# A change to a kernel

A Trainium2 kernel in raw Bass. Each change is traced through the code before it is run; then its result is given, and at the end why.

## The inputs

From the reference program:

~~~python
D_MODEL = 2048
BATCH = 1
SEQ = 256
DEPTH = 2
HEAD_DIM = 128
H_FOX = 6
H_DSA = 6
H_MEM = 4
D_FOX = H_FOX * HEAD_DIM
D_DSA = H_DSA * HEAD_DIM
D_MEMG = H_MEM * HEAD_DIM
D_MIX = D_FOX + D_DSA + D_MEMG
IDX_HEADS = 16
IDX_DIM = 64
INDEX_TOPK = 256
N_MEM = 256
Q_BLOCK = 128
ROPE_THETA = 10000.0
LN_EPS = 1e-5
ALPHA = (2 * DEPTH) ** 0.25
BETA = (8 * DEPTH) ** -0.25
NEG = -1e30
SPLITS = (
    D_FOX, D_FOX, D_FOX, D_FOX, H_FOX,
    D_DSA, D_DSA, D_DSA, D_DSA,
    IDX_HEADS * IDX_DIM, IDX_DIM, IDX_HEADS,
    D_MEMG, D_MEMG,
)
N_IN = sum(SPLITS)
DEPTH_2 = 1
N_ATTN_HEADS = 8
ATTN_WIDTH = N_ATTN_HEADS * HEAD_DIM
CONV_CHANNELS = D_MODEL - ATTN_WIDTH
CONV_GROUPS = 8
MIX_WIDTH = ATTN_WIDTH + CONV_CHANNELS
IN_COLS = 3 * ATTN_WIDTH + 2 * CONV_CHANNELS
MOBA_BLOCK = 256
MOBA_TOPK = 3
Q_CHUNK = 64
CONV_WIDTH = 31
D_FF = 4 * D_MODEL
RMS_EPS = 1e-6
_drawn_inputs = setup_inputs
def setup_inputs(seed=0):
    out = dict(first_inputs(seed))
    for name, value in second_inputs(seed + 1).items():
        if name != "x":
            out[name + "_2"] = value
    return out
def setup_inputs(seed=0):
    import zlib
    import numpy as np
    out = dict(_drawn_inputs(seed))
    spreads = {}
    factors = {'mem': 3.115,
     'w_mem_kv': 3.066,
     'g_mix_pre_2': 3.09,
     'b_glu_2': 3.892,
     'ln_conv_g_2': 40.175,
     'ln_conv_b_2': 37.521,
     'g_mix_post_2': 10.23,
     'g_ffn_pre_2': 35.426,
     'g_ffn_post_2': 56.217,
     'b_dw_2': 6.479}
    for name, (base, spread) in spreads.items():
        noise = np.random.default_rng([zlib.crc32(name.encode()), seed]).standard_normal(out[name].shape)
        drawn = base * np.exp(spread * noise) if base else spread * noise
        out[name] = __import__('jax').numpy.asarray(drawn.astype(out[name].dtype))
    for name, factor in factors.items():
        out[name] = (out[name] * factor).astype(out[name].dtype)
    return out
~~~

## The kernel

This version passes the check below. Parts that the changes do not touch are left out, as marked.

~~~python
from contextlib import ExitStack
import numpy as np
import concourse.bass as bass
from concourse import mybir
F32 = mybir.dt.float32
F32R = mybir.dt.float32r
ACT = mybir.ActivationFunctionType
ALU = mybir.AluOpType
AXX = mybir.AxisListType.X
P = 128
S = 256
ST = S // P
D = 2048
KT = D // P
DEPTH = 2
HD = 128
HF, HS, HM = 6, 6, 4
IH, IDIM = 16, 64
TOPK = min(256, S // 4)
H2 = 8
CONV = 1024
TAPS = 31
# ... lines 23 to 26 left out
SCALE = HD ** -0.5
# ... lines 28 to 32 left out
CW = 512
# ... lines 34 to 36 left out
NAR = IDIM + IH + HF
COLS = [(0, 512), (512, 512), (1024, 512), (1536, 256), (1792, 256)]
NC = len(COLS)
FCOLS = [(512 * n, 512) for n in range(4)]
NF = len(FCOLS)
class Chunk:
    def __init__(self, name, w, col, width, nk, flipped, row0, kt0, n):
        self.name, self.w, self.col, self.width, self.nk, self.flipped = name, w, col, width, nk, flipped
        self.row0, self.kt0, self.n = row0, kt0, n
        self.acc, self.blocks = None, []
        self.order = list(range(n))
def plan(a):
    by, chunk_at, accs = {}, {}, []
    def chunk(key, w, col, width=CW, flipped=False, nk=None, row0=0, kt0=0, kts=KT):
        nk = nk or 2 * CW // width
# ... lines 52 to 67 left out
        add(key, w, col, width=256, flipped=True)
# ... lines 69 to 95 left out
        for n, (col, width) in enumerate(COLS):
# ... lines 97 to 115 left out
    for n, (col, width) in enumerate(COLS):
        add(("ob", n), w, col, width=width, nk=2, row0=768, kt0=6, kts=10)
    for q in range(NQ):
        f1 = [("f1", q, j) for j in range(8)]
# ... lines 120 to 124 left out
        for n, (col, width) in enumerate(FCOLS):
# ... lines 126 to 128 left out
BLOCK2, BLOCK2_SLOTS = LAYER0 + DEPTH * LAYER_SLOTS, 117
FF0, FF_SLOTS = BLOCK2 + BLOCK2_SLOTS, 64
SCORES = {t: ("fox", h) for h, t in enumerate((40, 42, 48, 50, 56, 58))}
SCORES |= {64 + 2 * h: ("mem", h) for h in range(HM)}
SCORES |= {t: ("dsa", h) for h, t in enumerate((113, 115, 120, 122, 128, 130))}
SCORES2 = {58 + 8 * (h // 2) + 2 * (h % 2): ("ali", h) for h in range(H2)}
# ... lines 135 to 138 left out
def job_no(l, kind, h):
    return {"fox": 16 * l + h, "mem": 16 * l + HF + h, "dsa": 16 * l + HM + HF + h, "ali": 32 + h}[kind]
# ... lines 141 to 143 left out
    at, out = 0, {}
# ... lines 145 to 152 left out
def build(nc, a, out):
    by, chunk_at, acc_users = plan(a)
    with ExitStack() as ctx:
        def sb(name, shape, dt=F32):
            return ctx.enter_context(nc.sbuf_tensor(name, shape, dt))
        def sem(name):
            return ctx.enter_context(nc.semaphore(name))
# ... lines 160 to 163 left out
        xh, xl = xhl[:, :, 0], xhl[:, :, 1]
# ... lines 165 to 171 left out
        cb = sb("cb", [P, 4, CW])
# ... lines 173 to 180 left out
        tb = ctx.enter_context(nc.psum_tensor("tb", [P, 2, 512], F32))
        sbank = ctx.enter_context(nc.psum_tensor("sbank", [P, 512], F32))
        obank = ctx.enter_context(nc.psum_tensor("obank", [P, 512], F32))
# ... lines 184 to 193 left out
        def pair(v):
            return v.rearrange("p (h n) -> p h n", h=2)
# ... lines 196 to 198 left out
        def param(name, i, n=1):
            at = PARAM[name][0] + i
            return params[:, at:at + n]
# ... lines 202 to 214 left out
        q2T, k2T, v2 = cut(work, 0, H2, S), cut(work, 2048, H2, S), cut(work, 4096, ST, 1024)
# ... lines 216 to 218 left out
        mixed = [cut(work, 6144, ST, CW), cut(work, 7168, ST, CW), cut(work, 0, ST, CW), cut(work, 2048, ST, CW)]
        def mixed_cols(cols):
            col, width = cols
            return mixed[col // CW][:, :, col % CW:col % CW + width]
        rowp, rowf = cut(work, 4096, D), cut(work, 10480, D)
# ... lines 224 to 246 left out
        var, std, rstd, nt = (vec(k, 2) for k in ("var", "std", "rstd", "nt"))
        rstd2, rstdm, rstd3, rstd4, sq3, nmr = (vec(k, 2) for k in ("rstd2", "rstdm", "rstd3", "rstd4", "sq3", "nmr"))
        ssq = vec("ssq", 2 * NC).rearrange("p (s c) -> p s c", s=ST)
        fz, fe, fl, logf, cum = (vec(k, 12).rearrange("p (s h) -> p s h", s=ST) for k in ("fz", "fe", "fl", "logf", "cum"))
        wi = vec("wi", 32).rearrange("p (s h) -> p s h", s=ST)
        top8 = vec("top8", 16).rearrange("p (s k) -> p s k", s=ST)
        gb, bb = vec("gb", KT), vec("bb", KT)
        warm = vec("warm", 1)
        names = """ident_landed tables_landed rows_landed rowp_landed rowf_landed high_ready low_ready block_used
            s_full o_full m_ready e_ready r_ready p_ready pt_ready y_ready yhi_ready yt_ready kq_ready
            v_ready g_ready rot_ready nar_ready flog_in flog_e flog_ln logf_ready wi_ready warm_done ikt_ready slope_ready cross_ready folded
# ... lines 258 to 264 stand in the diff
         logf_ready, wi_ready, warm_done, ikt_ready, slope_ready, cross_ready, folded, cum_ready, decay_ready, rel_ready, rel_used,
# ... lines 266 to 272 stand in the diff
        t_no, s_no, o_no = {}, {}, {}
        def t_wait(eng, key):
            bank, n = t_no[key]
            eng.wait_ge(t_full[bank], n + 1)
            return tb[:, bank, :]
        def accs(c):
            b = 2 * (c.acc % 2)
            return acc[:, b:b + 2, 0:256 if c.width == 256 else CW]
# ... lines 281 to 296 left out
        def last_sides(block, side, g0, n, blocks=LEAD):
# ... lines 298 to 302 left out
        for g, (c, _) in chunk_at.items():
            landed[g] = landed.get(g - RING, 0) + (32 if c.name[0] == "nar" else 16)
# ... lines 305 to 308 left out
        def gates_out(l, kind, m):
            return 8 * l + {"mem": 0, "fox": 2, "dsa": 5}[kind] + m + 1
        def turned(k):
            return 10 * k[1] + {"iq": 1, "dq": 5, "dk": 6}[k[0]] + (1 if k[0] == "iq" else 2) * k[2]
# ... lines 313 to 319 stand in the diff
            return 10 + 2 * k[1] + 2 if k[0] == "v2" else 2 + 4 * k[1] + 2 * (k[0] == "dv") + k[2] + 1
        def ends(b, *kinds):
            c = chunk_at.get(b - 1, (None, 0))[0]
            return c.name if c and c.blocks[-1] == b - 1 and c.name[0] in kinds else None
        def index_shape(f):
            return (0, P, range(8 * f, 8 * f + 8)) if f < 2 else (1, S, range(4 * (f - 2), 4 * (f - 2) + 4))
        pool_blocks = [[LAYER0 + LAYER_SLOTS * l + b for b in range(40, 134) if b % 2] for l in range(DEPTH)]
        pool_blocks.append([BLOCK2 + b for b in range(18, 84)])
        by_pool = [g for blocks in pool_blocks for g in blocks]
        def low_taken(eng, g):
            if g in by_pool:
                eng.wait_ge(low_pool, by_pool.index(g) + 1)
            else:
                eng.wait_ge(low_ready, g + 1 - sum(p < g for p in by_pool))
        def low_part(eng, g, ready):
            eng.wait_ge(high_ready, g + 1)
            eng.tensor_tensor(part(low, g), part(raw, g), part(high, g).bitcast(F32), ALU.subtract).then_inc(ready, 1)
        block = ctx.enter_context(nc.Block())
        @block.tensor
        def _(pe):
            t_keys, s_keys, o_keys = [[], []], [], []
            def t_released(key):
                k = key[0]
                if k == "memT":
                    pe.wait_ge(xt_ready, key[1] + 1)
# ... lines 345 to 350 stand in the diff
                elif k == "N":
                    l, h = key[1:]
                    pe.wait_ge(decay_ready, HF * l + h + 1)
                elif k == "P":
                    pe.wait_ge(pt_ready, key[1] + 1)
                elif k == "nar":
                    pe.wait_ge(wi_ready, key[1] + 1)
                elif k == "cum":
                    pe.wait_ge(cum_ready, key[1] + 1)
# ... lines 360 to 368 left out
            def t_end(ins, key):
                ins.then_inc(t_full[t_no[key][0]], 1)
# ... lines 371 to 401 left out
            def acc_released(c):
# ... lines 403 to 409 left out
                elif k[0] in ("mg", "fg", "dg"):
                    pe.wait_ge(g_ready, gates_out(k[1], {"m": "mem", "f": "fox", "d": "dsa"}[k[0][0]], k[2]))
# ... lines 412 to 421 left out
                elif k[0] == "f1":
                    pe.wait_ge(relu_ready, 8 * k[1] + k[2] + 1)
                else:
                    pe.wait_ge(sum_ready, sums(*k))
            def transpose_unit(key, src, first):
                t = t_begin(key)
                for dt in range(2):
                    for s in range(ST):
                        ins = pe.transpose(t[:, dt * S + s * P:dt * S + s * P + P],
                                           src[:, s, first + dt * P:first + dt * P + P], ident)
                t_end(ins, key)
            def operands_ready(c, i):
                k, first = c.name, c.nk * i // 2 + c.nk // 2
# ... lines 435 to 445 stand in the diff
                    pe.wait_ge(yt_ready, 16 * k[1] + HF + HM + (2 * i - 4 if 3 <= i < 6 else 0))
                elif k[0] == "oa":
                    pe.wait_ge(yt_ready, 32 + 2 * i + 2)
                elif k[0] == "ob" and i == 0:
                    pe.wait_ge(yt_ready, 32 + H2)
                elif k[0] == "ob":
                    pe.wait_ge(ct_ready, i)
                elif k[0] == "f2":
                    pe.wait_ge(yt_ready, 40 + 8 * k[1] + i + 1)
            def weight_block(g, rows=(0, 1), between=None):
                c, i = chunk_at[g]
                k = c.name
                if k[0] == "nar":
                    outs = [sbank[0:NAR, 0:S]]
                    if i == 0:
                        s_begin(k)
                else:
                    outs = [accs(c)[:, s, :] for s in range(2)]
                    if i == 0 and c.acc >= 2:
                        acc_released(acc_users[c.acc - 2])
                vhs, vls, both = (yh, yl, yhl) if k[0] in ("mk", "mv", "o", "oa", "ob", "f2") else (xh, xl, None)
# ... lines 467 to 475 stand in the diff
                        if k[0] == "nar":
                            pe.matmul(outs[s], wh[:, t, at], vh, start=first, stop=False)
                            ins = pe.matmul(outs[s], wh[:, t, at], vl, start=False, stop=last)
# ... lines 479 to 488 stand in the diff
                        last = stop and t == c.nk - 1
                        at = slice(s * P, min(s * P + P, c.width if c.flipped else S))
                        vh = vhs[:, kt, :]
                        if k[0] == "nar":
                            ins = pe.matmul(outs[s], wl[:, t, at], vh, start=False, stop=last)
                        elif c.flipped:
                            ins = pe.matmul(acc[:, 2 * (c.acc % 2) + s, S:2 * S], wl[:, t, at], vh, start=False, stop=last)
# ... lines 496 to 502 stand in the diff
                    ins = with_high(False, g == c.blocks[-1])
                else:
                    with_high(g == c.blocks[0], False)
                    if between:
                        prob_transposes(*between)
                    ins = with_low(g == c.blocks[-1])
                if 1 in rows:
                    ins.then_inc(block_used, 1)
                elif g == c.blocks[-1]:
                    ins.then_inc(rows_half, 1)
# ... lines 513 to 537 left out
            def prob_transposes(l, kind, h):
# ... lines 539 to 541 left out
                blocks = [(0, 0), (1, 0), (0, 1), (1, 1)] if kind == "mem" else [(0, 0), (1, 0), (1, 1)]
# ... lines 543 to 545 left out
            def values(l, kind, h):
# ... lines 547 to 551 left out
                elif kind == "ali":
                    pe.wait_ge(v_ready, values_out(("v2", h // 4)))
# ... lines 554 to 570 left out
            def job_between(l, b, table):
                return (l, *table[b - 4]) if b - 4 in table else None
# ... lines 573 to 585 left out
            def spin(last_job, count):
                pe.wait_ge(m_ready, last_job + 1)
                for _ in range(count):
                    pe.matmul(sbank[:, 0:S], xh[:, 0, 0:P], xh[:, 0, :], start=True, stop=True)
# ... lines 590 to 595 left out
            for b in range(LAYER0):
# ... lines 597 to 599 left out
                weight_block(b)
                if 8 <= b < 24 and b % 2 == 1:
                    u = (b - 8) // 2
                    pe.wait_ge(x_landed[u // 2], 16)
                    transpose_unit(("xT", u), x, 256 * u)
            pe.wait_ge(tables_landed, 32)
# ... lines 606 to 615 stand in the diff
                        for s in range(ST):
                            ins = pe.transpose(t[:, s * P:s * P + NAR], y[0:NAR, 1, s * P:s * P + P],
                                               ident[0:NAR, 0:NAR])
                        t_end(ins, ("nar", l))
# ... lines 620 to 622 left out
                        pe.matmul(t[:, 0:HF], tri, logf[:, 0, :], start=True, stop=True)
                        pe.matmul(t[:, HF:2 * HF], ones, logf[:, 0, :], start=True, stop=False)
                        ins = pe.matmul(t[:, HF:2 * HF], tri, logf[:, 1, :], start=False, stop=True)
                        t_end(ins, ("cum", l))
# ... lines 627 to 641 stand in the diff
                    for s in range(ST):
                        ins = pe.matmul(t[:, s * P:s * P + P], rstd2[:, s:s + 1].broadcast_to([P, P]), ident,
                                        start=True, stop=True)
                    t_end(ins, ("rT",))
                attention(0, b, SCORES2)
# ... lines 647 to 652 left out
                if b == VAR_AT:
                    pe.wait_ge(csq_ready, 1)
                    s_begin(("cvar",))
                    for ct in range(8):
# ... lines 657 to 668 stand in the diff
                    weight_block(FF0 + b)
            for s in range(ST):
                for b in range(NQ * FF_SLOTS - 4, NQ * FF_SLOTS):
                    weight_block(FF0 + b, (s,))
        @block.scalar
        def _(act):
            def round_block(g):
# ... lines 676 to 678 left out
                act.activation(part(high, g), part(raw, g), ACT.Copy).then_inc(high_ready, 1)
            def unit_high(key, dst):
                t = t_wait(act, key)
                act.activation(dst, pair(t), ACT.Copy).then_inc(hi_ready, 1)
            def acc_done(c):
                if c.flipped:
                    act.wait_ge(folded, flip_no(c) + 1)
                else:
                    act.wait_ge(block_used, c.blocks[-1] + 1)
            def cross_out(name):
                c = by[name]
                n = flip_no(c)
                act.wait_ge(block_used, c.blocks[-1] + 1)
                if flips.index(c):
                    act.wait_ge(folded, n)
                act.activation(cross, crosses(c), ACT.Copy).then_inc(cross_ready, 1)
            def exps(l, kind, h):
                j = job_no(l, kind, h)
                act.wait_ge(m_ready, j + 1)
                if kind == "mem" and j >= 2:
                    t_wait(act, ("P", j - 2))
                for s in range(ST):
                    n = S if (kind == "mem" or s) else P
                    src = sbank[:, s * S:s * S + n] if kind == "mem" else sc[:, j % 2, s, 0:n]
# ... lines 703 to 714 left out
            def prob_copy(l, kind, h):
                j = job_no(l, kind, h)
                t = t_wait(act, ("P", j))
# ... lines 718 to 720 left out
                act.activation(pt[:, j % 2, 0:n], t[:, 0:n], ACT.Copy).then_inc(pt_ready, 1)
            def y_high(l, kind, h):
                j = job_no(l, kind, h)
                if kind == "ali":
                    act.wait_ge(o_full, o_no[("job", j)] + 1)
                    src = obank[:, 0:S]
                else:
                    act.wait_ge(y_ready, j + 1)
                    src = y[:, j % 2, :]
                act.activation(yh[:, tile_of(kind, h), :], src, ACT.Copy).then_inc(yhi_ready, 1)
            def slopes(h):
                act.wait_ge(m_ready, job_no(0, "ali", h))
                act.activation(nfox, dist, ACT.Copy, scale=2.0 ** (-8.0 * (h + 1) / H2)).then_inc(slope_ready, 1)
# ... lines 734 to 750 left out
            n_sq = [0]
            def squares(src, c, rows=(0, 1)):
                for s in rows:
                    if n_sq[0]:
                        act.wait_ge(sq_ready, n_sq[0])
                    act.activation(junk[:, 0:src.shape[-1]], src[:, s, :], ACT.Square, accum_out=ssq[:, s, c:c + 1]).then_inc(sq_ready, 1)
                    n_sq[0] += 1
            def copied_out(name):
# ... lines 759 to 761 left out
                if k == "mv":
                    act.activation(vm[l], accs(c), ACT.Copy).then_inc(v_ready, 1)
                elif k in ("fv", "dv"):
                    if name == ("dv", l, 0):
                        act.wait_ge(o_full, o_no[("job", job_no(l, "fox", HF - 1))] + 1)
                    at = CW * name[2]
                    act.activation(vN[:, :, at:at + c.width], accs(c), ACT.Copy).then_inc(v_ready, 1)
                elif k in ("mk", "fq", "fk", "mq"):
                    dst = {"mk": kmT[l], "fq": qT, "fk": kT, "mq": mqT}[k][:, 2 * name[2]:2 * name[2] + 2, :]
                    scale = SCALE if k in ("fq", "mq") else 1.0
                    act.activation(dst, accs(c), ACT.Copy, scale=scale).then_inc(kq_ready, 1)
                else:
                    if k == "dg":
                        act.wait_ge(y_ready, job_no(l, "fox", HF - 1) + 1)
# ... lines 776 to 793 left out
            for l in range(DEPTH):
                g0 = LAYER0 + LAYER_SLOTS * l
                def layer_side(b, l=l, g0=g0):
# ... lines 797 to 805 left out
                    if b == 10:
                        act.wait_ge(block_used, by[("nar", l)].blocks[-1] + 1)
                        act.activation(y[0:NAR, 1, :], sbank[0:NAR, 0:S], ACT.Copy).then_inc(nar_ready, 1)
                    if b == 11:
# ... lines 810 to 812 left out
                        act.activation(fl, fe, ACT.Ln, bias=1.0).then_inc(flog_ln, 1)
                    if b == 150:
                        root_ahead()
                    if IDX_AT <= b < IDX_AT + 6:
                        f = b - IDX_AT
                        n = 6 * l + f
                        if n >= 2:
                            act.wait_ge(rel_used, n - 1)
# ... lines 821 to 848 stand in the diff
                if b - 4 in SCORES2:
                    prob_copy(0, *SCORES2[b - 4])
                new = ends(BLOCK2 + b, "val", "gt", "q2", "k2")
                if new:
                    cross_out(new)
                name = ends(BLOCK2 + b, "v2") or ends(BLOCK2 + b - 1, "gt")
                if b in (4, 5, 7, 8):
                    c = (4, 5, 7, 8).index(b)
# ... lines 857 to 860 left out
                if name and name[0] == "v2":
                    m = name[1]
                    acc_done(by[name])
                    act.activation(v2[:, :, CW * m:CW * m + CW], accs(by[name]), ACT.Copy).then_inc(vraw_ready, 1)
                if b in (19, 33):
# ... lines 866 to 868 left out
                    for s in range(ST):
                        v = v2[:, s, CW * m:CW * m + CW]
                        act.activation(v, v, ACT.Copy, scale=rstd2[:, s:s + 1]).then_inc(v_ready, 1)
# ... lines 872 to 885 left out
                if SILU_AT <= b < SILU_AT + 4:
                    u = b - SILU_AT
                    act.wait_ge(cn_ready, u + 1)
                    for ct in (2 * u, 2 * u + 1):
                        act.activation(cv[:, ct, :], cv[:, ct, :], ACT.Silu, bias=param("cb", ct),
                                       scale=param("cg", ct)).then_inc(silu_ready, 1)
                    act.wait_ge(silu_ready, 2 * u + 2)
                    act.activation(yh[:, 8 + 2 * u:8 + 2 * u + 2, :], cv[:, 2 * u:2 * u + 2, :],
                                   ACT.Copy).then_inc(ch_ready, 1)
# ... lines 895 to 902 left out
            act.wait_ge(sum_ready, sums("ob", NC - 1))
# ... lines 904 to 906 left out
            for u in range(8):
                t = t_wait(act, ("h2T", u))
                for dt in range(2):
                    kt = 2 * u + dt
                    ins = act.activation(xh[:, kt, :], t[:, dt * S:dt * S + S], ACT.Copy, scale=param("gffn", kt))
                ins.then_inc(hi_ready, 1)
                if u >= 2:
                    round_block(FF0 + 2 + u)
            def relu_square(name):
# ... lines 916 to 921 left out
                act.activation(f.rearrange("p (h n) -> p h n", h=2), accs(c), ACT.Relu).then_inc(relu_ready, 1)
                act.wait_ge(relu_ready, n + 1)
                act.activation(f, f, ACT.Square).then_inc(fsq_ready, 1)
                act.wait_ge(fsq_ready, n + 1)
                act.activation(flat(yh[:, 2 * j:2 * j + 2, :]), f, ACT.Copy).then_inc(yhi_ready, 1)
            def ff_side(b):
# ... lines 928 to 930 left out
                if b in (10, 12, 14, 16):
                    c = (b - 10) // 2
                    act.wait_ge(norm_ready, norms(2, 2 * c + 1))
# ... lines 934 to 948 left out
        def _(dve):
            n_done = [0]
            def step(ins):
                n_done[0] += 1
                ins.then_inc(dve_done, 1)
                return n_done[0]
            def link(ins):
                dve.wait_ge(dve_done, step(ins))
            def acc_done(c):
                dve.wait_ge(block_used, c.blocks[-1] + 1)
# ... lines 959 to 962 left out
            def low_block(g):
                if g not in by_pool:
                    low_part(dve, g, low_ready)
            def unit_low(key, hi, lo, n_hi):
                t = t_wait(dve, key)
                dve.wait_ge(hi_ready, n_hi)
                dve.tensor_tensor(lo, pair(t), hi.bitcast(F32), ALU.subtract).then_inc(xt_ready, 1)
            def rope(k):
# ... lines 971 to 983 left out
                dve.wait_ge(dve_done, last)
# ... lines 985 to 991 left out
            def row_rms(n, n_sq, r, pieces, meanwhile=None):
                dve.wait_ge(sq_ready, n_sq)
                link(dve.tensor_reduce(nt, ssq[:, :, 0:pieces], AXX, ALU.add))
                dve.tensor_scalar(var, nt, 1.0 / D, RMS_EPS, ALU.mult, ALU.add).then_inc(var_ready, 1)
                if meanwhile:
                    meanwhile()
                dve.wait_ge(std_ready, n)
                return newton(var, std, r, nt)
            def max_of_scores(l, kind, h):
                j = job_no(l, kind, h)
                r = 2 * (j % 4)
                if kind == "fox":
                    t = t_wait(dve, ("N", l, h))
# ... lines 1005 to 1016 left out
                else:
                    if j >= 2:
                        t_wait(dve, ("P", j - 2))
                    n0, n1 = (ndsa[:, 0:P], ndsa[:, S:2 * S]) if kind == "dsa" else (nfox[:, 0:P], nfox[:, P:3 * P])
                    scale = SCALE if kind == "dsa" else 1.0
# ... lines 1022 to 1025 left out
                dve.tensor_scalar(nmx[:, r:r + 2], mx[:, r:r + 2], -1.0, None, ALU.mult).then_inc(m_ready, 1)
# ... lines 1027 to 1031 left out
            def gate(l, kind, h):
# ... lines 1033 to 1040 left out
                dve.tensor_tensor(y[:, j % 2, :], obank[:, 0:S], g[:, h, :], ALU.mult).then_inc(y_ready, 1)
            def y_low(l, kind, h):
                j, n = job_no(l, kind, h), tile_of(kind, h)
                dve.wait_ge(yhi_ready, j + 1)
                src = obank[:, 0:S] if kind == "ali" else y[:, j % 2, :]
                dve.tensor_tensor(yl[:, n, :], src, yh[:, n, :].bitcast(F32), ALU.subtract).then_inc(yt_ready, 1)
# ... lines 1047 to 1074 left out
            def residual(l, c):
# ... lines 1076 to 1079 left out
                t_wait(dve, ("nT", l, 2 * c + 1))
# ... lines 1081 to 1083 left out
            for l in range(DEPTH):
                g0 = LAYER0 + LAYER_SLOTS * l
                last = [0]
                def add_residual(n, l=l):
                    c = by[("o", l, n)]
                    col, width = COLS[n]
# ... lines 1090 to 1097 left out
                def layer_side(b, l=l, g0=g0):
# ... lines 1099 to 1115 left out
                    if b == 11:
                        t = t_wait(dve, ("nar", l))[:, 0:S].rearrange("p (s n) -> p s n", s=ST)
# ... lines 1118 to 1122 left out
                        dve.tensor_scalar(wi, t[:, :, IDIM:IDIM + IH], IH ** -0.5, None, ALU.mult).then_inc(wi_ready, 1)
# ... lines 1124 to 1128 left out
                    if b == 15:
                        t = t_wait(dve, ("cum", l))
# ... lines 1131 to 1146 left out
                def index_sum(l, f):
# ... lines 1148 to 1152 left out
                    for c in range(len(heads) // 2):
                        for e, dst in ((0, iscore), (1, itaken)):
                            h = heads[2 * c + e]
                            src, w = rel[f % 2][e][:, c * n:c * n + n], wi[:, s, h:h + 1]
                            if len(done) >= 2:
                                dve.wait_ge(dve_done, done[-2])
# ... lines 1159 to 1167 left out
                    dve.wait_ge(dve_done, done[-1])
                def select_round(r, l=l):
                    both = ((0, P), (1, S))
                    if r == 0:
# ... lines 1172 to 1174 left out
                        dve.wait_ge(dve_done, n_done[0])
# ... lines 1176 to 1178 left out
                        dve.wait_ge(dve_done, n_done[0])
                    src = iscore if r == 0 else itaken
                    for s, n in both:
                        step(dve.max(top8[:, s, :], src[:, s, 0:n]))
                    dve.wait_ge(dve_done, n_done[0])
                    for s, n in both:
                        step(dve.match_replace(itaken[:, s, 0:n], top8[:, s, :], src[:, s, 0:n], TAKEN))
                    dve.wait_ge(dve_done, n_done[0])
                slots(low_block, layer_side, g0, LAYER_SLOTS, TURN if l else LEAD)
                last_sides(low_block, layer_side, g0, LAYER_SLOTS, LEAD - 1)
                nxt = g0 + LAYER_SLOTS
                add_residual(NC - 1)
                dve.wait_ge(dve_done, last[0])
                for s in range(ST):
                    step(dve.bn_aggr(mv[:, s, :], stats[:, s, :, :].rearrange("p c k -> p (c k)")))
                dve.wait_ge(dve_done, n_done[0])
                dve.tensor_scalar(var, mv[:, :, 1], LN_EPS, None, ALU.add).then_inc(var_ready, 1)
                dve.wait_ge(std_ready, l + 1)
# ... lines 1197 to 1202 stand in the diff
                    g, b_ = (gb, bb) if st else (param("gain", 0, KT), param("bias", 0, KT))
                    if u >= 4:
                        dve.wait_ge(xt_ready, 16 + n - 3)
                    for dt in range(2):
                        kt = 2 * u + dt
# ... lines 1208 to 1217 stand in the diff
                    low_block(nxt + 2 + u)
            def ff_sum(name):
                n, c = name[2], by[name]
                acc_done(c)
                for s in range(ST):
                    rows = mixed_cols(FCOLS[n])[:, s, :]
                    ins = dve.scalar_tensor_tensor(out=rows, in0=accs(c)[:, s, :], scalar=sq3[:, s:s + 1], in1=rows,
                                                   op0=ALU.mult, op1=ALU.add)
                ins.then_inc(sum_ready, 1)
                dve.wait_ge(sum_ready, sums(*name))
            def mix_sum(name):
                c = by[name]
                acc_done(c)
                if name[0] == "oa":
                    ins = dve.tensor_copy(mixed[name[1]], accs(c))
                else:
                    rows = mixed_cols(COLS[name[1]])
                    ins = dve.tensor_tensor(rows, rows, accs(c), ALU.add)
                ins.then_inc(sum_ready, 1)
                dve.wait_ge(sum_ready, sums(*name))
            def gain_rows(cols, row, n_sq):
                dve.wait_ge(sq_ready, n_sq)
# ... lines 1240 to 1252 stand in the diff
                src, w = hT[:, ct, tap:tap + S], param("wdw", TAPS * ct + tap)
                sums_at = conv_bank[:, k2 % 2, :]
                if k2 == 0:
                    dve.wait_ge(hT_ready, m + 1)
                if k >= 2:
                    dve.wait_ge(conv_step, k - 1)
                if tap == 0:
                    ins = dve.tensor_scalar(sums_at, src, w, param("bdw", ct), ALU.mult, ALU.add)
                else:
                    ins = dve.scalar_tensor_tensor(out=cv[:, ct, :] if tap == TAPS - 1 else sums_at, in0=src, scalar=w,
                                                   in1=sums_at, op0=ALU.mult, op1=ALU.add)
                ins.then_inc(conv_step, 1)
            def block2_side(b):
# ... lines 1266 to 1270 left out
                if b == 10:
                    row_rms(3, 8, rstd2, 4).then_inc(rs_ready, 1)
                if b == 12:
                    t = t_wait(dve, ("rT",))
                    step(dve.tensor_copy(rT, t[:, 0:S]))
                    dve.tensor_scalar(rqT, t[:, 0:S], SCALE, None, ALU.mult).then_inc(rt_ready, 1)
                    dve.wait_ge(rt_ready, 1)
                if name:
# ... lines 1279 to 1284 left out
                    pair = slice(2 * m, 2 * m + 2)
# ... lines 1286 to 1288 left out
                    dve.tensor_tensor(dst, accs(c), r, ALU.mult).then_inc(vg2_ready if k in ("val", "gt") else qk2_ready, 1)
# ... lines 1290 to 1305 left out
                if b == MEAN_AT:
                    dve.wait_ge(s_full, s_no[("cmean",)] + 1)
                    dve.scalar_tensor_tensor(out=cv, in0=sbank[:, 0:S].unsqueeze(1).broadcast_to([P, 8, S]),
                                             scalar=-1.0 / CONV, in1=cv, op0=ALU.mult, op1=ALU.add).then_inc(yc_ready, 1)
                if b == VAR_AT:
                    dve.wait_ge(s_full, s_no[("cvar",)] + 1)
                    dve.tensor_scalar(cvar_b, sbank[:, 0:S], 1.0 / CONV, LN_EPS, ALU.mult, ALU.add).then_inc(var_ready, 1)
                if b == VAR_AT + 1:
                    dve.wait_ge(std_ready, 4)
                    link(newton(cvar_b, cstd_b, crs_b, cnt_b))
                if SILU_AT - 1 <= b < SILU_AT + 3:
                    u = b - SILU_AT + 1
                    at = cv[:, 2 * u:2 * u + 2, :]
                    dve.tensor_tensor(at, at, crs_b.unsqueeze(1).broadcast_to([P, 2, S]), ALU.mult).then_inc(cn_ready, 1)
                if SILU_AT + 1 <= b < SILU_AT + 5:
                    u = b - SILU_AT - 1
                    at = slice(8 + 2 * u, 8 + 2 * u + 2)
                    dve.wait_ge(ch_ready, u + 1)
                    dve.tensor_tensor(yl[:, at, :], cv[:, 2 * u:2 * u + 2, :], yh[:, at, :].bitcast(F32),
# ... lines 1325 to 1331 stand in the diff
                    gain_rows(COLS[n], rowp, 8 + 2 * (n + 1))
# ... lines 1333 to 1341 stand in the diff
                t = t_wait(dve, ("h2T", u))
                dve.wait_ge(hi_ready, 32 + u + 1)
                for dt in range(2):
                    kt = 2 * u + dt
                    ins = dve.scalar_tensor_tensor(out=xl[:, kt, :], in0=t[:, dt * S:dt * S + S],
# ... lines 1347 to 1356 stand in the diff
                    fold(new)
                name = ends(FF0 + b, "f2") or ends(FF0 + b - 2, "f1")
                if b == 18:
                    link(row_rms(6, 16 + 2 * NC, rstd3, 4))
                    link(dve.tensor_tensor(sq3, rstd3, rstd3, ALU.mult))
                if b in (20, 24, 28, 32):
                    link(dve.memset(mixed[(b - 20) // 4], 0.0))
                if name and name[0] == "f1":
# ... lines 1365 to 1372 left out
            n_sq = 16 + 2 * NC
# ... lines 1374 to 1376 left out
            for s in range(ST):
                rows, at = mixed_cols(FCOLS[NF - 1])[:, s, :], slice(s, s + 1)
                if s:
                    acc_done(last)
                else:
                    dve.wait_ge(rows_half, 1)
# ... lines 1383 to 1386 left out
                dve.wait_ge(sq_ready, n_sq + 2 * NF - 1 + s)
                link(dve.tensor_reduce(nt[:, at], ssq[:, s:s + 1, 0:NF], AXX, ALU.add))
                dve.tensor_scalar(var[:, at], nt[:, at], 1.0 / D, RMS_EPS, ALU.mult, ALU.add).then_inc(var_ready, 1)
                dve.wait_ge(std_ready, 7 + s)
                link(newton(var[:, at], std[:, at], rstd4[:, at], nt[:, at]))
                for c in range(NF):
                    mine = x[:, s, CW * c:CW * c + CW]
                    dve.scalar_tensor_tensor(out=mine, in0=mixed[c][:, s, :] if c < NF - 1 else cb[:, s, :],
                                             scalar=rstd4[:, at], in1=mine, op0=ALU.mult,
                                             op1=ALU.add).then_inc(fin_ready, 1)
        @block.sync
        def _(sp):
            sp.dma_start(ident, a["consts"][:, 0:P]).then_inc(ident_landed, 16)
            mem_rows = a["mem"][0].rearrange("(s p) d -> p s d", p=P)
            def load(g, rows, col):
# ... lines 1402 to 1405 left out
                if c.name[0] == "nar":
                    sp.dma_start(dst[:, :, 0:IDIM + IH], rows[:, :, C_IK:C_IK + IDIM + IH]).then_inc(landed_in, 16)
                    sp.dma_start(dst[:, :, IDIM + IH:NAR], rows[:, :, C_FL:C_FL + HF]).then_inc(landed_in, 16)
                else:
                    sp.dma_start(dst, rows[:, :, col:col + c.width]).then_inc(landed_in, 16)
# ... lines 1411 to 1418 left out
            for s in range(ST):
                for c in range(NF):
                    sp.wait_ge(fin_ready, NF * s + c + 1)
                    at = slice(CW * c, CW * c + CW)
                    sp.dma_start(rows_out[:, s, at], x[:, s, at]).then_inc(out_done, 16)
            sp.wait_ge(out_done, 16 * ST * NF)
        @block.gpsimd
        def _(pool):
            t_wait(pool, ("memT", 6))
            t_wait(pool, ("memT", 7))
# ... lines 1429 to 1436 left out
            for l in range(DEPTH):
                for g in pool_blocks[l]:
                    low_part(pool, g, low_pool)
                pool.wait_ge(block_used, by[("o", l, NC - 1)].blocks[-1] + 1)
# ... lines 1441 to 1444 left out
            pool.wait_ge(o_full, o_no[("job", job_no(0, "ali", H2 - 1))] + 1)
            pool.dma_start(rowp, a["g_mix_post_2"][0].partition_broadcast(P)).then_inc(rowp_landed, 16)
# ... lines 1447 to 1453 left out
    after = (j > i).astype(f)
# ... lines 1455 to 1491 left out
~~~

## The check

Each version is built for the chip and then run in the instruction-level simulator with its race detector on. The run must end, and the outputs must be finite and agree with the reference within bounds. A version can fail by a data race, a semaphore race, a deadlock, NaN or inf, wrong values, a read of memory that it has not written, or a refusal by the build. The simulator fills memory that was never written with NaN and refuses most reads of bytes that still belong to an earlier tile.

## Change 1, to the kernel above

~~~diff
--- before.py
+++ after.py
@@ -258,7 +258,7 @@
             cum_ready decay_ready rel_ready rel_used hi_ready xt_ready var_ready std_ready nmr_ready
             norm_ready aff_ready sum_ready sq_ready xres_ready rs_ready rt_ready vg2_ready qk2_ready
             sig_ready vraw_ready hT_ready conv_step low_pool yc_ready csq_ready cn_ready silu_ready ch_ready ct_ready
-            relu_ready fsq_ready fin_ready out_done dve_done rows_half""".split()
+            relu_ready fsq_ready fin_ready out_done dve_done norm_dve rows_half""".split()
         (ident_landed, tables_landed, rows_landed, rowp_landed, rowf_landed, high_ready,
          low_ready, block_used, s_full, o_full, m_ready, e_ready, r_ready, p_ready, pt_ready, y_ready,
          yhi_ready, yt_ready, kq_ready, v_ready, g_ready, rot_ready, nar_ready, flog_in, flog_e, flog_ln,
@@ -266,7 +266,7 @@
          hi_ready, xt_ready, var_ready, std_ready, nmr_ready, norm_ready, aff_ready, sum_ready, sq_ready,
          xres_ready, rs_ready, rt_ready, vg2_ready, qk2_ready, sig_ready, vraw_ready, hT_ready,
          conv_step, low_pool, yc_ready, csq_ready, cn_ready, silu_ready, ch_ready, ct_ready, relu_ready,
-         fsq_ready, fin_ready, out_done, dve_done, rows_half) = (sem(n) for n in names)
+         fsq_ready, fin_ready, out_done, dve_done, norm_dve, rows_half) = (sem(n) for n in names)
         mem_landed, x_landed = ([sem(f"{n}_landed{i}") for i in range(4)] for n in ("mem", "x"))
         raw_landed = [sem(f"raw_landed{i}") for i in range(RING)]
         t_full = [sem(f"t_full{i}") for i in range(2)]
@@ -313,7 +313,9 @@
         def sums(kind, *at):
             return {"o": 0, "oa": 2 * NC, "ob": 2 * NC + 4, "f2": 3 * NC + 4}[kind] + (NF if kind == "f2" else NC) * sum(at[:-1]) + at[-1] + 1
         def norms(phase, u):
-            return 5 * phase + (u + 1 if u < 2 else 2 + u // 2)
+            if phase < DEPTH:
+                return 4 * phase + (1 if u == 0 else u // 2 + 1)
+            return 4 * DEPTH + (u + 1 if u < 2 else 2 + u // 2)
         def values_out(k):
             if k[0] == "mv":
                 return k[1] + 1
@@ -345,6 +347,7 @@
                 elif k == "xT":
                     pe.wait_ge(xt_ready, 8 + key[1] + 1)
                 elif k == "nT":
+                    pe.wait_ge(hi_ready, 16 + 8 * key[1] + key[2] + 1)
                     pe.wait_ge(aff_ready, 8 * key[1] + key[2] + 1)
                 elif k == "h2T":
                     pe.wait_ge(xt_ready, 32 + key[1] + 1)
@@ -435,11 +438,11 @@
                 if k[0] in ("mk", "mv"):
                     pe.wait_ge(xt_ready, first)
                 elif k[0] == "fv" and k[2] == 0:
-                    pe.wait_ge(xt_ready, 8 + 8 * k[1] + first)
+                    pe.wait_ge(hi_ready, 8 + 8 * k[1] + first)
                 elif k == ("v2", 0):
-                    pe.wait_ge(xt_ready, 24 + first)
+                    pe.wait_ge(hi_ready, 24 + first)
                 elif k in (("f1", 0, 0), ("f1", 0, 1)):
-                    pe.wait_ge(xt_ready, 32 + first)
+                    pe.wait_ge(xt_ready, 32 + first - (0 if i % 2 else 1))
                 elif k[0] in ("o", "oa", "ob", "f2") and k[-1]:
                     pass
                 elif k[0] == "o":
@@ -467,9 +470,18 @@
                 operands_ready(c, i)
                 wh, wl = part(high, g), part(low, g)
                 tiles = [(t, c.kt0 + c.nk * i + t, s) for t in range(c.nk) for s in rows[:len(outs)]]
+                xl_last = k[0] == "fv" and k[2] == 0 or k == ("v2", 0)
+                def low_rows(stop):
+                    pe.wait_ge(xt_ready, (24 if k[0] == "v2" else 8 + 8 * k[1]) + c.nk * i // 2 + c.nk // 2)
+                    for t, kt, s in tiles:
+                        ins = pe.matmul(outs[s], vls[:, kt, s * P:s * P + P], wh[:, t, :], start=False,
+                                        stop=stop and t == c.nk - 1)
+                    return ins
                 def with_high(start, stop):
                     pe.wait_ge(high_ready, g + 1)
                     for t, kt, s in tiles:
+                        if k in (("f1", 0, 0), ("f1", 0, 1)) and (t, s) == (2, rows[0]):
+                            pe.wait_ge(xt_ready, 32 + c.nk * i // 2 + c.nk // 2)
                         first, last = start and t == 0, stop and t == c.nk - 1
                         at = slice(s * P, min(s * P + P, c.width if c.flipped else S))
                         vh, vl = vhs[:, kt, :], vls[:, kt, :]
@@ -479,10 +491,12 @@
                         elif c.flipped:
                             vhl = both[:, :, kt, :] if both is not None else flat(xhl[:, kt])
                             ins = pe.matmul(acc[:, 2 * (c.acc % 2) + s, :], wh[:, t, at], vhl, start=first, stop=last)
+                        elif xl_last:
+                            pe.matmul(outs[s], vh[:, at], wh[:, t, :], start=first, stop=False)
                         else:
                             pe.matmul(outs[s], vh[:, at], wh[:, t, :], start=first, stop=False)
                             ins = pe.matmul(outs[s], vl[:, at], wh[:, t, :], start=False, stop=last)
-                    return ins
+                    return None if xl_last else ins
                 def with_low(stop):
                     low_taken(pe, g)
                     for t, kt, s in tiles:
@@ -496,7 +510,15 @@
                         else:
                             ins = pe.matmul(outs[s], vh[:, at], wl[:, t, :], start=False, stop=last)
                     return ins
-                if c.blocks.index(g) % 2:
+                if xl_last:
+                    if i % 2:
+                        with_low(False)
+                        with_high(False, False)
+                    else:
+                        with_high(i == 0, False)
+                        with_low(False)
+                    ins = low_rows(i == c.n - 1)
+                elif c.blocks.index(g) % 2:
                     with_low(False)
                     if between:
                         prob_transposes(*between)
@@ -606,10 +628,10 @@
             for l in range(DEPTH):
                 g0 = LAYER0 + LAYER_SLOTS * l
                 for b in range(LAYER_SLOTS):
+                    weight_block(g0 + b, between=job_between(l, b, SCORES))
                     if l and b < 6:
                         pe.wait_ge(norm_ready, norms(l - 1, b + 2))
                         transpose_unit(("nT", l - 1, b + 2), x, 256 * (b + 2))
-                    weight_block(g0 + b, between=job_between(l, b, SCORES))
                     if b == 11:
                         pe.wait_ge(nar_ready, l + 1)
                         t = t_begin(("nar", l))
@@ -627,15 +649,16 @@
                     if IDX_AT <= b < IDX_AT + 6:
                         index_scores(l, b - IDX_AT)
                     attention(l, b, SCORES)
-                spin(job_no(l, "dsa", HS - 1), 36)
+                spin(job_no(l, "dsa", HS - 1), 32)
+                pe.wait_ge(norm_ready, norms(l, 0))
                 for u in range(2):
-                    pe.wait_ge(norm_ready, norms(l, u))
+                    pe.wait_ge(norm_dve, 2 * l + u + 1)
                     transpose_unit(("nT", l, u), x, 256 * u)
             for b in range(BLOCK2_SLOTS):
+                weight_block(BLOCK2 + b, between=job_between(0, b, SCORES2))
                 if b < 6:
                     pe.wait_ge(norm_ready, norms(1, b + 2))
                     transpose_unit(("nT", 1, b + 2), x, 256 * (b + 2))
-                weight_block(BLOCK2 + b, between=job_between(0, b, SCORES2))
                 if b == 12:
                     pe.wait_ge(rs_ready, 1)
                     t = t_begin(("rT",))
@@ -657,12 +680,12 @@
                         ins = pe.matmul(sbank[:, 0:S], ones, hsq[:, ct, :], start=(ct == 0), stop=(ct == 7))
                     ins.then_inc(s_full, 1)
             pe.wait_ge(var_ready, 4)
-            spin(job_no(0, "ali", H2 - 1), 46)
+            spin(job_no(0, "ali", H2 - 1), 36)
             for u in range(2):
                 pe.wait_ge(norm_ready, norms(2, u))
                 transpose_unit(("h2T", u), x, 256 * u)
             for b in range(NQ * FF_SLOTS):
-                for u in {1: (2, 3), 2: (4,), 3: (5,), 4: (6,), 5: (7,)}.get(b, ()):
+                for u in {1: (2, 3), 3: (4, 5), 5: (6, 7)}.get(b, ()):
                     pe.wait_ge(norm_ready, norms(2, u))
                     transpose_unit(("h2T", u), x, 256 * u)
                 if b < NQ * FF_SLOTS - 4:
@@ -821,28 +844,34 @@
                         for e, bank, full, no in ((0, sbank, s_full, s_no), (1, obank, o_full, o_no)):
                             act.wait_ge(full, no[("idx", l, f)] + 1)
                             act.activation(rel[f % 2][e], bank[:, :], ACT.Relu, scale=IDIM ** -0.5).then_inc(rel_ready, 1)
-                def normalise(u, n=1):
-                    for s in range(ST):
+                def normalise(u, n=1, halves=ST):
+                    for s in range(halves):
                         at = x[:, s, 256 * u:256 * (u + n)]
                         ins = act.activation(at, at, ACT.Identity, bias=nmr[:, s:s + 1], scale=rstd[:, s:s + 1])
                     ins.then_inc(norm_ready, 1)
                 def affine_high(n):
-                    u = n % 8
-                    act.wait_ge(aff_ready, n + 1)
-                    act.activation(xh[:, 2 * u:2 * u + 2, :], pair(cb[:, u % 4, :]), ACT.Copy).then_inc(hi_ready, 1)
+                    st, u = divmod(n, 8)
+                    t = t_wait(act, ("nT", st, u))
+                    g, b_ = (gb, bb) if st else (param("gain", 0, KT), param("bias", 0, KT))
+                    for dt in range(2):
+                        kt = 2 * u + dt
+                        ins = act.activation(xh[:, kt, :], t[:, dt * S:dt * S + S], ACT.Identity,
+                                             bias=b_[:, kt:kt + 1], scale=g[:, kt:kt + 1])
+                    ins.then_inc(hi_ready, 1)
                 slots(round_block, layer_side, g0, LAYER_SLOTS, TURN if l else LEAD)
                 last_sides(round_block, layer_side, g0, LAYER_SLOTS)
                 nxt = g0 + LAYER_SLOTS
                 root(l + 1)
                 round_block(nxt + 3)
                 act.wait_ge(nmr_ready, l + 1)
-                normalise(0)
-                normalise(1)
-                normalise(2, 2)
+                normalise(0, 1, 1)
                 for u in range(8):
                     affine_high(8 * l + u)
-                    if u in (0, 2):
-                        normalise(u + 4, 2)
+                    if u == 1:
+                        normalise(2, 2)
+                        normalise(4, 2)
+                    if u == 3:
+                        normalise(6, 2)
                     if u >= 2:
                         round_block(nxt + 2 + u)
             def block2_side(b):
@@ -1197,6 +1226,12 @@
                 link(newton(var, std, rstd, nt))
                 dve.scalar_tensor_tensor(out=nmr, in0=mv[:, :, 0], scalar=-1.0, in1=rstd, op0=ALU.mult,
                                          op1=ALU.mult).then_inc(nmr_ready, 1)
+                dve.wait_ge(nmr_ready, l + 1)
+                for u, s in ((0, 1), (1, 0), (1, 1)):
+                    at = x[:, s, 256 * u:256 * u + 256]
+                    ins = dve.tensor_scalar(at, at, rstd[:, s:s + 1], nmr[:, s:s + 1], ALU.mult, ALU.add)
+                    if s:
+                        ins.then_inc(norm_dve, 1)
                 def affine(n):
                     st, u = divmod(n, 8)
                     t = t_wait(dve, ("nT", st, u))
@@ -1208,10 +1243,10 @@
                         ins = dve.tensor_scalar(cb[:, u % 4, dt * S:dt * S + S], t[:, dt * S:dt * S + S],
                                                 g[:, kt:kt + 1], b_[:, kt:kt + 1], ALU.mult, ALU.add)
                     ins.then_inc(aff_ready, 1)
-                affine(8 * l)
                 for u in range(8):
-                    if u < 7:
-                        affine(8 * l + u + 1)
+                    dve.wait_ge(hi_ready, 16 + 8 * l + u + 1)
+                    affine(8 * l + u)
+                    dve.wait_ge(aff_ready, 8 * l + u + 1)
                     dve.wait_ge(hi_ready, 16 + 8 * l + u + 1)
                     dve.tensor_tensor(xl[:, 2 * u:2 * u + 2, :], pair(cb[:, u % 4, :]),
                                       xh[:, 2 * u:2 * u + 2, :].bitcast(F32), ALU.subtract).then_inc(xt_ready, 1)
@@ -1240,13 +1275,14 @@
                 col, width = cols
                 g = row[:, col:col + width].unsqueeze(1).broadcast_to([P, ST, width])
                 link(dve.tensor_tensor(mixed_cols(cols), mixed_cols(cols), g, ALU.mult))
-            def add_rows(u, n, r, ready):
+            def add_rows(u, n, r, ready, src=None):
                 for s in range(ST):
                     at = x[:, s, 256 * u:256 * (u + n)]
-                    rows = mixed[u // 2][:, s, 256 * (u % 2):256 * (u % 2 + n)]
+                    rows = mixed[u // 2][:, s, 256 * (u % 2):256 * (u % 2 + n)] if src is None else src[:, s, :]
                     ins = dve.scalar_tensor_tensor(out=at, in0=rows, scalar=r[:, s:s + 1], in1=at,
                                                    op0=ALU.mult, op1=ALU.add)
-                ins.then_inc(ready, 1)
+                if ready is not None:
+                    ins.then_inc(ready, 1)
             def conv_op(k):
                 m, k2 = divmod(k, 2 * TAPS)
                 tap, ct = k2 // 2, 2 * m + k2 % 2
@@ -1325,7 +1361,7 @@
                                       ALU.subtract).then_inc(ct_ready, 1)
                 if b in (97, 102, 107, 112):
                     mix_sum(("ob", (b - 97) // 5))
-                if b in (99, 104, 109, 114):
+                if b in (99, 104, 109):
                     n = (b - 99) // 5
                     if n == 0:
                         dve.wait_ge(rowp_landed, 16)
@@ -1333,9 +1369,13 @@
             slots(low_block, block2_side, BLOCK2, BLOCK2_SLOTS, TURN)
             last_sides(low_block, block2_side, BLOCK2, BLOCK2_SLOTS, LEAD - 1)
             mix_sum(("ob", NC - 1))
-            low_block(FF0 + 2)
             n_sq = 8 + 2 * NC
-            link(row_rms(5, n_sq, rstdm, NC, lambda: gain_rows(COLS[NC - 1], rowp, n_sq)))
+            gain_rows(COLS[NC - 2], rowp, n_sq - 2)
+            col, width = COLS[NC - 1]
+            last_rows = cb[:, 0, :].rearrange("p (s n) -> p s n", s=ST)
+            g = rowp[:, col:col + width].unsqueeze(1).broadcast_to([P, ST, width])
+            link(dve.tensor_tensor(last_rows, mixed_cols(COLS[NC - 1]), g, ALU.mult))
+            link(row_rms(5, n_sq, rstdm, NC))
             add_rows(0, 1, rstdm, norm_ready)
             add_rows(1, 1, rstdm, norm_ready)
             for u in range(8):
@@ -1347,10 +1387,13 @@
                                                    scalar=param("gffn", kt), in1=xh[:, kt, :].bitcast(F32),
                                                    op0=ALU.mult, op1=ALU.subtract)
                 ins.then_inc(xt_ready, 1)
-                if u in (1, 2, 4):
-                    add_rows({1: 2, 2: 4, 4: 6}[u], 2, rstdm, norm_ready)
-                if u >= 1:
-                    low_block(FF0 + 2 + u)
+                if u in (1, 3):
+                    add_rows(u + 1, 2, rstdm, norm_ready)
+                if u == 5:
+                    add_rows(6, 1, rstdm, None)
+                    add_rows(7, 1, rstdm, norm_ready, last_rows)
+                for b in {1: (2, 3), 3: (4,), 5: (5, 6), 7: (7, 8, 9)}.get(u, ()):
+                    low_block(FF0 + b)
             def ff_side(b):
                 new = ends(FF0 + b, "f1")
                 if new:
~~~

### Trace

1. The hunks in order.
- Names: adds semaphore `norm_dve` to both lists, at the same place.
- `norms`: 4 counts per layer phase, then for phase 2 8 plus the old formula without its `5 * phase`.
- `t_released("nT")`: also waits on `hi_ready`.
- `operands_ready`: `fv`/`v2` chunk 0 wait on `hi_ready`; the first `f1` chunks wait one count less on even `i`.
- `weight_block`: `low_rows`, a mid-block wait, and `xl_last` ordering.
- PE loops: weight block before the transpose, spins of 32 and 36, a `norm_dve` wait, a new h2T table.
- ACT: `normalise` by halves; `affine_high` reads PSUM bank `tb`.
- DVE: normalises three pieces of x; `affine` runs after ACT.
- `add_rows`: optional source and semaphore.
- Tail: gains moved, the last one written to `cb[:, 0]`, low blocks regrouped.

2. Does `norm_ready` still match? Per layer ACT increments at `normalise(0,1,1)`, `(2,2)`, `(4,2)` and `(6,2)`: 1, 2, 3, 4. `norms(0,·)` gives u=0: 1; u=2,3: 2; u=4,5: 3; u=6,7: 4. Layer 1 starts at 4 and gives 5 to 8. Phase 2: `add_rows` 0, 1, 2-3, 4-5 and 6-7 give 9, 10, 11, 12, 13; `norms(2,2)`=11, `norms(2,4)`=12, `norms(2,6)`=13. The piece `add_rows(6,1,rstdm,None)` has no increment, but piece 7 follows on the same engine and increments; VectorE is a strict FIFO per the Trainium skill (TensorE page), and the counts agree.

3. Units 0 and 1 at the end of a layer. x[:,0,0:256] is ACT's. DVE does (0,1), increment to 2l+1; (1,0), no increment; (1,1), increment to 2l+2. PE waits `norms(l,0)`, then `norm_dve` 2l+1 for unit 0 and 2l+2 for unit 1. All four half-pieces are covered. DVE operands: `rstd` is linked, `nmr` is followed by `dve.wait_ge(nmr_ready, l + 1)`, and the x sums by `dve.wait_ge(dve_done, last[0])`. ACT and DVE columns and rows are disjoint. Both [P,1] scalars are F32.

4. Can PE advance with the block ahead of the transpose? Width 512 gives nk = 2, so block i needs unit i: `hi_ready` 8+8l+i+1, then `xt_ready` of the same number. With l=1, block 0: 17, unit 0, transposed before the loop. After block 0 comes unit 2, after block 1 unit 3, after block 5 unit 7. Block 2 needs unit 2, already issued; block 7 needs unit 7. For `v2`, 24+i+1 matches n = 8+i. Nothing waits on a later transpose.

5. Do ACT and DVE feed it? ACT: unit 0, unit 1, `normalise(2,2)`, `normalise(4,2)`, unit 2, `round_block(nxt+4)`, and so on. DVE: wait hi 17+n, affine into cb, wait aff, subtract, `low_block(nxt+2+u)`. `low_block(nxt+3)` at u=1 needs `round_block(nxt+3)`, which ACT issues before its loop. `low_block(nxt+4)` needs ACT's u=2, which needs unit 2 from PE after block 0; block 0 needs only unit 0. PE's block 4 needs low nxt+4 from DVE u=2. Unit 7 comes after block 5, whose low part came at u=3. The chain always points back.

6. Is a bank read by ACT and DVE together? The PSUM page warns that even two reads of one bank and quadrant collide. `affine_high` reads tb; DVE has `dve.wait_ge(hi_ready, 16 + 8 * l + u + 1)` before `affine`. PE rewrites the bank two units later, after `hi_ready` and `aff_ready` of the older unit. So the three accesses are chained.

7. xh, xl and cb reuse. ACT writes xh unit 0 after t_full of the nT transpose, which PE issues after spin's reads of xh; matmuls complete in order. cb slot u%4 is now read by DVE alone; for u=4, l=1, the wait is 16+12-3=25, the count after n=8's subtract. xl is written after the same t_full. For ACT's new scalars gb and bb the writer is left out; if DVE wrote them or waited for them earlier, `nmr_ready` carries that to ACT.

8. Accumulation in `xl_last`. Block 0: `with_high(True, False)` starts both banks at t=0, low adds, low_rows adds. Odd i: low first, no start, while the group is open. Last, i=7: `low_rows(True)` stops at t=1 for each s. Each of xh·wh, xh·wl and xl·wh occurs once. `with_high` returns None but `ins` is taken from `low_rows`. Dropping `between` matters only for slots from 44 on in a layer or 62 in block 2, while eight-block chunk 0 lies early. The `order` of these chunks is left out; the unit waits presume ascending i.

9. `f1` waits. FF_SLOTS 64 = 8·4 + 4·8 fits nk = 4 for f1. i=0: wait 33; at t=2 (kt 2, unit 1) wait 34. i=1: 36 at once, because low goes first. i=2: 37, then 38 at t=2. The low part of an even block comes after high, so it is covered too.

10. Could the regrouped low blocks starve PE? Lows 0 and 1 come from `last_sides`, as the removed line began at 2. DVE u=1 gives 2,3; u=3 gives 4; u=5 gives 5,6; u=7 gives 7,8,9. PE: block 0 needs xt 34; units 2,3; block 1; block 2 needs xt 36 at most and low 2; units 4,5 need norm 12, given at u=3; block 3; block 4 needs low 4 and xt 38 at most; units 6,7 need norm 13, given at u=5 before lows 5,6. ACT's `round_block(FF0+6)` at u=4 needs h2T 4, issued after block 2. `FF0+9` at u=7 follows blocks that need lows 5 or 6 at most for any ring of three or more. Does anything loop? No. The new table makes units 4,5 available from slot 3 and 6,7 from slot 5, as the old one had them by.

11. Tail gains. `gain_rows(COLS[3], rowp, 16)` equals the removed call's 8+2·4. The last gain writes cb[:,0,:] viewed as 2×256 from mixed[3][..., 256:512]; ACT's squares only read that source, so no wait is needed. `add_rows(7, ..., last_rows)` reads `src[:, s, :]`, 256 wide, into x[..., 1792:2048]. Piece 6 reads mixed[3][..., 0:256]. Linked writes precede both. The memset of mixed[3] comes at b=32, after `row_rms` waited for all squares. Other users of cb in block 2 are in omitted lines, so none can be asserted.

12. Other readers. `residual` waits t_full of nT unit 2c+1; PE issues the even unit earlier and in order. Its x inputs from ACT and DVE were awaited by PE. ACT's squares use `norms(2, 2c+1)`: 10 to 13, all met.

13. Weighing. Counts, bank ordering, accumulation flags and progress all close. The riskiest new access is ACT's read of the nT bank that DVE also reads, closed by the `hi_ready` wait before `affine`. What remains is unseen use of cb, gb and chunk order. The forecast is a pass.

Verdict before the run: it passes the check (chance of passing: 83 in 100).

### Result

The version passed the check. It also gave the right result on a Trainium2 chip.

## Why change 1 passed

A near version failed with a data race:

~~~text
PsumBankConflict: PSUM bank conflict (core 0): Activation READ(tb) and the earlier DVE READ(tb) both use PSUM bank 4, partitions 0-31, and nothing orders them: the earlier instruction is DVE instruction #489 and engine Activation is only synchronized with DVE instructions through #485.
[cut]
~~~

From that version to this one:

~~~diff
--- before.py
+++ after.py
@@ -1245,4 +1245,5 @@
                     ins.then_inc(aff_ready, 1)
                 for u in range(8):
+                    dve.wait_ge(hi_ready, 16 + 8 * l + u + 1)
                     affine(8 * l + u)
                     dve.wait_ge(aff_ready, 8 * l + u + 1)
~~~

The easiest place to break is the transposed x tile in `tb`. Before the change only DVE's `affine` read it, and ACT's `affine_high` copied from `cb`. Now `affine_high` reads `t[:, dt * S:dt * S + S]` from the same bank as soon as `t_wait(act, ("nT", st, u))` passes, and `affine` still reads that bank after its own `t_wait`. Both waits are met by one PE increment, so they order neither reader against the other.

The new `dve.wait_ge(hi_ready, 16 + 8 * l + u + 1)` before `affine(8 * l + u)` makes DVE start only after ACT has finished unit u. PE overwrites a bank only after `hi_ready` and `aff_ready` of the unit that held it, which carries the order on to ACT's next read there.

The near version lacks exactly that wait. Its message names an Activation read and an earlier DVE read of `tb`, bank 4, partitions 0-31, with nothing ordering them; the line pair, `affine` against `affine_high`, is likely, since the message names no source line. The message gives the conflict. The PSUM page gives the same rule for trn2: two engines in one bank and quadrant at once collide, reads against reads included. The near version's outcome on a chip is not run; this version's right result there is reported.

The trace in hindsight. Step 6 decided it: it asked whether ACT and DVE read one bank together and closed that with the line the near version lacks. Recounted: `norm_ready` reaches 4 and 8 after the layers, then 9 to 13; `norm_dve` is 2l+1 and 2l+2; the `cb` wait at u=4, l=1 is 25.

Among the steps resting on left-out lines are step 7 on who writes `gb` and `bb`, step 8 on ascending block order, and step 11 on other users of `cb`. Step 10's "block 2 needs xt 36 at most" assumes that the first two `f1` chunks alternate; in sequence, block 2 would be i=2 and need 37 and then 38, before units 4 and 5 are transposed. The pass settles these doubts for the simulator's run.

To carry over. When a second engine starts reading a PSUM bank that another engine already reads, check for a semaphore wait between the two readers, because a shared wait on the producer does not order them and the PSUM page counts read against read as a collision.
